# A change to a kernel

A Trainium2 kernel in raw Bass. Each change is traced through the code before it is run; then its result is given, and at the end why.

## The inputs

From the reference program:

~~~python
D_MODEL = 1024
BATCH = 1
SEQ = 512
DEPTH = 1
DEC_BATCH = 8
DEC_SEQ = 1
PAST_LEN = 2048
PAGE_SIZE = 128
HEAD_DIM = 64
MIX_WIDTH = D_MODEL
SGU_GROUPS = (MIX_WIDTH // 2) // HEAD_DIM
ATT_HEADS = (MIX_WIDTH // 2) // HEAD_DIM
SGU_WIDTH = SGU_GROUPS * HEAD_DIM
ATT_WIDTH = ATT_HEADS * HEAD_DIM
PROJ_COLS = 2 * SGU_WIDTH + 3 * ATT_WIDTH
CHUNK = 128
BLOCK = 128
DILATED_PATTERNS = ((128, 1), (512, 4), (2048, 16))
MAX_WINDOW = 2048
ROPE_THETA = 10000.0
N_EXPERT_GROUPS = 4
EXPERTS_PER_GROUP = 8
N_EXPERTS = N_EXPERT_GROUPS * EXPERTS_PER_GROUP
EXPERT_TOP_K = 2
D_EXPERT = 128
EPS = 1e-6
kernel_name = "hybrid_sgu_dilated_attn_hmoe_step"
_drawn_inputs = setup_inputs
def setup_inputs(seed: int = 0) -> dict:
    key = jax.random.key(seed)
    ks = jax.random.split(key, 20)
    f32 = jnp.float32
    nrm = lambda k, shape, scale: jax.random.normal(k, shape, f32) * scale
    buf = min(MAX_WINDOW, PAST_LEN)
    return {
        "x_prompt": nrm(ks[0], (BATCH, SEQ, D_MODEL), 1.0),
        "x_sample": nrm(ks[1], (DEC_BATCH, DEC_SEQ, D_MODEL), 1.0),
        "cache_win_k": nrm(ks[2], (DEPTH, DEC_BATCH, buf, ATT_HEADS, HEAD_DIM), 1.0),
        "cache_win_v": nrm(ks[3], (DEPTH, DEC_BATCH, buf, ATT_HEADS, HEAD_DIM), 1.0),
        "ln1_g": 1.0 + nrm(ks[4], (DEPTH, D_MODEL), 0.02),
        "w_in": nrm(ks[5], (DEPTH, D_MODEL, PROJ_COLS), D_MODEL ** -0.5),
        "sgu_norm_g": 1.0 + nrm(ks[6], (DEPTH, SGU_GROUPS, HEAD_DIM), 0.02),
        "sgu_w": nrm(ks[7], (DEPTH, SGU_GROUPS, CHUNK, CHUNK), CHUNK ** -0.5),
        "sgu_b": 1.0 + nrm(ks[8], (DEPTH, SGU_GROUPS, CHUNK), 0.02),
        "w_out": nrm(ks[9], (DEPTH, MIX_WIDTH, D_MODEL), MIX_WIDTH ** -0.5),
        "ln2_g": 1.0 + nrm(ks[10], (DEPTH, D_MODEL), 0.02),
        "w_router_group": nrm(ks[11], (DEPTH, D_MODEL, N_EXPERT_GROUPS), D_MODEL ** -0.5),
        "b_router_group": nrm(ks[12], (DEPTH, N_EXPERT_GROUPS), 0.01),
        "w_router_expert": nrm(ks[13], (DEPTH, D_MODEL, N_EXPERTS), D_MODEL ** -0.5),
        "b_router_expert": nrm(ks[14], (DEPTH, N_EXPERTS), 0.01),
        "w_gate": nrm(ks[15], (DEPTH, N_EXPERTS, D_MODEL, D_EXPERT), D_MODEL ** -0.5),
        "w_up": nrm(ks[16], (DEPTH, N_EXPERTS, D_MODEL, D_EXPERT), D_MODEL ** -0.5),
        "w_down": nrm(ks[17], (DEPTH, N_EXPERTS, D_EXPERT, D_MODEL), D_EXPERT ** -0.5),
        "lnf_g": 1.0 + nrm(ks[18], (D_MODEL,), 0.02),
    }
def setup_inputs(seed=0):
    import zlib
    import numpy as np
    out = dict(_drawn_inputs(seed))
    spreads = {}
    factors = {'sgu_norm_g': 2.786, 'ln2_g': 2.704, 'b_router_expert': 5.683, 'lnf_g': 2.908}
    for name, (base, spread) in spreads.items():
        noise = np.random.default_rng([zlib.crc32(name.encode()), seed]).standard_normal(out[name].shape)
        drawn = base * np.exp(spread * noise) if base else spread * noise
        out[name] = __import__('jax').numpy.asarray(drawn.astype(out[name].dtype))
    for name, factor in factors.items():
        out[name] = (out[name] * factor).astype(out[name].dtype)
    return out
~~~

## The kernel

This version passes the check below. Parts that the changes do not touch are left out, as marked.

~~~python
from contextlib import ExitStack
import numpy as np
import concourse.bass as bass
from concourse import mybir
F32 = mybir.dt.float32
I32 = mybir.dt.int32
F16 = mybir.dt.float16
ALU = mybir.AluOpType
ACT = mybir.ActivationFunctionType
AX = mybir.AxisListType.X
P = 128
D = 1024
KD = D // P
SEQ = 512
NS = 8
NT = SEQ // P + 1
HEADS, HD = 8, 64
W = HEADS * HD
# ... lines 19 to 29 left out
ROWS = SEQ + NS
# ... lines 31 to 54 left out
def constants():
# ... lines 56 to 78 left out
    for k in range(2):
        for t in range(NT):
            at = C_VAL + 2 * (k * NT + t)
            c[:, at] = t * P + r - FAR
            c[:, at + 1] = k * ROWS + t * P + r - FAR
# ... lines 84 to 124 left out
TASKS = [(i, h) for i in range(4) for h in range(HEADS)]
# ... lines 126 to 134 left out
ROOM = [32 - 4 * (i + 1) for i, h in TASKS]
# ... lines 136 to 145 left out
def fill_of(n):
    return share_of(n + 1) if n + 1 < len(TASKS) else []
# ... lines 148 to 157 left out
TURN_AFTER = {28: ("sgu", 0), 29: ("sgu", 1), 30: ("sgu", 2), 31: ("sgu", 3)}
def build(nc, x_prompt, x_sample, cache_k, cache_v, ln1_g, w_in, sgu_g, sgu_wt, sgu_w, sgu_bt, sgu_b,
          w_out, ln2_g, w_router, b_router, w_gate, w_up, w_down, lnf_g, const,
          y_prompt, y_sample, k_prompt, v_prompt, k_sample, v_sample, sgu_v_sample):
    h2_dram = nc.dram_tensor("h2_rows", (ROWS, D), F32, kind="Internal").ap()
    q_dram = nc.dram_tensor("sample_q", (NS, W), F32, kind="Internal").ap()
    x2_dram = nc.dram_tensor("tokens_between", (ROWS, D), F32, kind="Internal").ap()
    y2_dram = nc.dram_tensor("expert_rows", (2 * ROWS, D), F32, kind="Internal").ap()
    with ExitStack() as ctx:
        def sb(name, shape, dt=F32):
            return ctx.enter_context(nc.sbuf_tensor(name, shape, dt))
        def sem(name):
            return ctx.enter_context(nc.semaphore(name))
# ... lines 171 to 175 left out
        ident = sb("ident", [P, P])
# ... lines 177 to 247 left out
        yrow = cut(wflat, 0, 2, D)
        rows = cut(big, 0, NT, 2, D)
        x_end, gain_end = cut(big, 12288, NT, D), big[:, 12288 + NT * D:12288 + (NT + 1) * D]
        xg = cut(hflat, 0, 2, D)
# ... lines 252 to 262 left out
        gvb = gv[:, 0:W]
# ... lines 264 to 296 left out
        gates_tmp = cut(wflat, 1536, 3, 2 * NT)
        slot_no = wflat[:, 1566:1566 + 2 * NT]
        tab = table.bitcast(I32)
        val_q = [cut(gv[:, :].bitcast(F16), 0, 2 * NT, 2, PAIRS),
                 cut(wflat[:, 0:1536].bitcast(F16), 0, 2 * NT, 2, TOTAL - PAIRS)]
        banks = [ctx.enter_context(nc.psum_tensor(f"bank{i}", [P, 512], F32)) for i in range(8)]
        acc, tp, sbk, ptb, ovb = banks[0:2], banks[2:4], banks[4:6], banks[6], banks[7]
# ... lines 304 to 311 stand in the diff
        v_in = [sem(f"v_in{i}") for i in range(2)]
        squares, h_ready = sem("squares"), sem("h_ready")
        tp_ready, tp_free_a, tp_free_d = sem("tp_ready"), sem("tp_free_scalar"), sem("tp_free_vector")
        turn_high, w_high, w_split, fin_high = sem("turn_high"), sem("w_high"), sem("w_split"), sem("fin_high")
        va_squared, va_sum, va_root = sem("va_squared"), sem("va_sum"), sem("va_root")
        acc_ready, free_d, free_a = sem("acc_ready"), sem("acc_free_vector"), sem("acc_free_scalar")
        q_ready, k_ready = sem("q_ready"), sem("k_ready")
# ... lines 319 to 327 left out
        sample_part, sample_part_copied, sample_sum, small_in = [
            sem(n) for n in ("sample_part", "sample_part_copied", "sample_sum", "small_in")]
        sq2, h2_ready, r_done = sem("sq2"), sem("h2_ready"), sem("router_done")
        gcol_in, wr_scaled, half_ms, times_gain = [sem(n) for n in ("gcol_in", "wr_scaled", "half_ms", "times_gain")]
        rms_inverse, logits_done = sem("rms_inverse"), sem("logits_done")
        h2w = [sem(f"h2_written{t}") for t in range(NT)]
        dv, dv_more = sem("vector_step"), sem("vector_step_more_rounds")
# ... lines 335 to 341 stand in the diff
        gu_in = [sem(f"gate_up_in{i}") for i in range(SLOTS)]
        down_in = [sem(f"down_in{i}") for i in range(SLOTS)]
        gidx_copied, sidx_copied = sem("gidx_copied"), sem("sidx_copied")
        x_landed = [sem(f"x_landed{i}") for i in range(2)]
        y_landed = [sem(f"y_landed{i}") for i in range(2)]
        turned, xt_a, xt_d, gu_done, silu_done, hid_done, hid_turned, hid_copied, down_done, y_a, y_d = [
            sem(n) for n in ("turned", "x_copied_scalar", "x_copied_vector", "gate_up_done", "silu_done", "hid_done",
                             "hid_turned", "hid_copied", "down_done", "y_copied_scalar", "y_copied_vector")]
# ... lines 350 to 356 stand in the diff
        w_out_v = w_out.rearrange("a (k p) n -> (a p) k n", p=P)
        gate_v = [w[0].rearrange("e (p k) f -> p e (k f)", k=KD) for w in (w_gate, w_up)]
        down_v = w_down[0].rearrange("e p n -> p e n")
        yp = y_prompt.rearrange("a (t p) d -> (a t) p d", p=P)
        ys = y_sample.rearrange("b a d -> (b a) d")
        def free_wait(eng, n):
            if n >= 2:
# ... lines 364 to 371 left out
        def dram_rows(table, t):
            return table[t * P:t * P + rows_of(t), :]
        def gate_up_load(sp, j, m):
            sp.dma_start(places[j % SLOTS][:, m], gate_v[m][:, 2 * j:2 * j + 2, :]).then_inc(gu_in[j % SLOTS], 16)
        def down_load(sp, j):
            sp.dma_start(places[j % SLOTS][:, 2], down_v[:, 2 * j:2 * j + 2, :]).then_inc(down_in[j % SLOTS], 16)
        def read_rows(sp, t, k):
# ... lines 379 to 384 stand in the diff
            sp.dma_start(x[:, 0, :], xp[0]).then_inc(x_in[0], 16)
            sp.dma_start(gain[:, :], ln1_g.partition_broadcast(P)).then_inc(gain_in, 16)
            def load_w(n):
                if n == 4:
                    sp.wait_ge(self_s, 1)
                    sp.wait_ge(tp_ready, TURN[("k", NT - 2)] + 1)
                    sp.wait_ge(out_k, 32)
# ... lines 392 to 412 left out
            def load_q(b):
                sp.dma_start(qb[:, b % 2, :], q_dram[b].partition_broadcast(P)).then_inc(kq_in[b % 2], 16)
# ... lines 415 to 421 left out
            load_w(0)
            sp.dma_start(x[0:NS, NT - 1, :], xs).then_inc(x_in[NT - 1], 16)
            for t in range(2, NT - 1):
                sp.dma_start(x[:, t, :], xp[t]).then_inc(x_in[t], 16)
            sp.dma_start(cos[:, :, :], const[:, C_ROPE:C_ROPE + NT * HD].rearrange("p (t n) -> p t n", t=NT)).then_inc(rope_in, 16)
            sp.dma_start(sin[:, :, :], const[:, C_ROPE + NT * HD:C_LTRI].rearrange("p (t n) -> p t n", t=NT)).then_inc(rope_in, 16)
            sp.dma_start(small[:, :], const[:, C_M100:C_END]).then_inc(small_in, 16)
# ... lines 429 to 435 stand in the diff
            by_chunk = w_router.rearrange("p k n -> (p k) n").rearrange("(c p) n -> p c n", p=P)
            sp.dma_start(wr[:, :, :], by_chunk).then_inc(consts_in, 16)
            sp.dma_start(gcol[:, :], ln2_g.rearrange("(c p) -> p c", p=P), allow_slow_non_contiguous=True).then_inc(gcol_in, 16)
            sp.dma_start(rbias[:, :], b_router.partition_broadcast(P)).then_inc(consts_in, 16)
            sp.dma_start(bcol[:, :], sgu_bt).then_inc(consts_in, 16)
            sp.dma_start(w00[:, :], sgu_w.partition_broadcast(NS)).then_inc(consts_in, 16)
            sp.dma_start(b0[:, :], sgu_b.partition_broadcast(NS)).then_inc(consts_in, 16)
# ... lines 443 to 455 left out
            sp.dma_start(wt[:, :, :], sgu_wt).then_inc(wt_in, 16)
# ... lines 457 to 464 left out
            sp.wait_ge(masked_s, len(TASKS))
            sp.wait_ge(s_ready, len(TASKS))
# ... lines 467 to 489 left out
            def store_x(t):
                left(sp, ("out", 2 * t + 1))
                sp.dma_start(dram_rows(x2_dram, t), x[0:rows_of(t), t, :]).then_inc(x_stored, 16)
# ... lines 493 to 497 left out
            sp.wait_ge(x_stored, 16 * NT)
# ... lines 499 to 527 left out
                reload_down(j, j + 1 - SLOTS)
            more = sp.value_load(flag[0:1, 0:1], min_val=0, max_val=1)
            with sp.If(more > 0):
                with sp.Fori(PAIRS, TOTAL - PAIRS + 1, PAIRS) as base:
                    for j in range(PAIRS):
                        reload(base, j)
                for b in range(2):
                    sp.wait_ge(y_landed[b], 8 * TOTAL)
# ... lines 536 to 542 stand in the diff
                for k in range(2):
                    read_rows(sp, t, k)
            for k in range(2):
                for t in BY_PE:
                    read_rows(sp, t, k)
            for i, t in enumerate(LAST_ORDER[:-1]):
                sp.wait_ge(y_ready, i + 1)
                sp.dma_start(yp[t] if t < NT - 1 else ys, x_end[0:rows_of(t), t, :]).then_inc(y_out, 16)
# ... lines 551 to 556 left out
        def _(pool):
# ... lines 558 to 574 left out
            pool.wait_ge(wt_in, 16)
            nc.gpsimd.affine_select(out=wt[:, :, :], in_=wt[:, :, :], compare_op=ALU.is_ge, fill=0.0, base=0,
                                    pattern=[[0, HEADS], [1, P]], channel_multiplier=-1).then_inc(wt_mask, 1)
            pool.wait_ge(va_ready, NT)
            pool.dma_start(sgu_v_sample.rearrange("a b t h d -> (a b t) (h d)"), vn[0:NS, 4, :]).then_inc(out_s, 16)
            left(pool, ("v", NT - 1))
            pool.dma_start(vp, vv[:, 0:4, :]).then_inc(out_v, 16)
            pool.dma_start(v_sample.rearrange("a b t h d -> (a b t) (h d)"), vv[0:NS, 4, :]).then_inc(out_v, 16)
            for at, t in enumerate(OUT_ORDER):
                pool.wait_ge(h2_ready, at + 1)
# ... lines 585 to 591 stand in the diff
            def gather(n, b, first=False):
                if not first:
                    pool.wait_ge(turned, n - 1)
                index = tab[:, n:n + 1] if isinstance(n, int) else idxg[:, b:b + 1]
                if not isinstance(n, int):
# ... lines 597 to 605 stand in the diff
                    nc.gpsimd.tensor_copy(index, tab[:, bass.ds(n + TOTAL, 1)]).then_inc(sidx_copied, 1)
                    pool.wait_ge(sidx_copied, n - (PAIRS - 1))
                pool.wait_ge(y_a, n + 1)
                pool.wait_ge(y_d, n + 1)
                nc.gpsimd.indirect_dma_start(
                    out=y2_dram, out_offset=bass.IndirectOffsetOnAxis(ap=index, axis=0),
                    in_=yrow[:, b, :], in_offset=None,
# ... lines 613 to 619 stand in the diff
                    if j >= 2 or not isinstance(base, int):
                        pool.wait_ge(y_landed[j % 2], base * 8 + 16 * (j // 2))
                    scatter(base + j, j % 2)
                for b in range(2):
                    pool.wait_ge(y_landed[b], base * 8 + 8 * PAIRS)
            work(0)
            pool.wait_ge(flag_ready, 1)
# ... lines 627 to 634 left out
        def _(act):
            act.dma_start(ident[:, :], const[:, C_IDENT:C_IDENT + P]).then_inc(ident_in, 16)
# ... lines 637 to 688 left out
            def copy_entry_part(kind):
                n = ENTRY_PARTS.index(kind)
                act.wait_ge(sample_part, n + 1)
                nc.scalar.activation(entry_partial, (ovb if kind == "va" else sbk[0])[:, :],
# ... lines 693 to 733 left out
            def exps(n):
                width = P * (TASKS[n][0] + 1)
# ... lines 736 to 739 left out
            def copy_pt(n):
                width = P * (TASKS[n][0] + 1)
                act.wait_ge(p_turned, n + 1)
                if n >= 2:
                    act.wait_ge(pv_done, n // 2)
                nc.scalar.activation(pt_sb[:, n % 2, 0:width], ptb[:, 0:width], ACT.Copy).then_inc(pt_copied, 1)
# ... lines 746 to 749 left out
            def turn_head(kind, t):
                act.wait_ge(acc_ready, UNIT[("u", t)] + 1)
                turn_split((kind, t), hT[:, 0, 0:4, cols(t)])
            def copy_part(half):
                n = UNIT[("part", half)]
                act.wait_ge(acc_ready, n + 1)
                nc.scalar.activation(partial[half], acc[n % 2][:, :], ACT.Copy).then_inc(free_a, 1)
            exps(0)
# ... lines 758 to 766 stand in the diff
                    if kind == "part":
                        act.wait_ge(prods, NS)
# ... lines 769 to 778 stand in the diff
                                         accum_out=stat[0:64, 12:13]).then_inc(sexp, 1)
            high_att(NT - 2)
            act.wait_ge(fin_ready, 1)
            nc.scalar.activation(hT[:, 0, 4:8, cols(NT - 1)], fin.rearrange("p (c b) -> p c b", c=4),
                                 ACT.Copy, scale=H_UP).then_inc(fin_high, 1)
            turn_head("sgu", NT - 1)
            split_high(6, 3)
            act.wait_ge(h_ready, NT)
            act.dma_start(gain[:, :], ln2_g.partition_broadcast(P)).then_inc(gain_in, 16)
            def square2(t, half):
# ... lines 789 to 794 left out
                nc.scalar.activation(sbk[half][0:n, :], x[0:n, t, cols_], ACT.Square, scale=D ** -0.5,
# ... lines 796 to 850 left out
            def copy_x(n, b):
                act.wait_ge(half_turned, n + 1)
                nc.scalar.activation(xT[:, b, 0:4, :], sbk[0][:, :].rearrange("p (k c) -> p k c", k=4),
# ... lines 854 to 860 left out
            def copy_y(n, b, first=False):
# ... lines 862 to 864 left out
                nc.scalar.activation(yrow[:, b, 0:512], (acc, tp)[b][0][:, :], ACT.Copy).then_inc(y_a, 1)
            def work(base):
                copy_x(base, 0)
                for j in range(PAIRS):
# ... lines 869 to 871 left out
                    if j >= 1:
                        copy_y(base + (j - 1), (j - 1) % 2, isinstance(base, int) and j <= 2)
# ... lines 874 to 909 left out
        def _(dve):
# ... lines 911 to 933 left out
            dve.wait_ge(gain_in, 16)
# ... lines 935 to 981 left out
            dve.wait_ge(rope_in, 32)
# ... lines 983 to 1006 left out
            def add_mask(n):
                i, h = TASKS[n]
                width = P * (i + 1)
                dve.wait_ge(s_ready, n + 1)
                if n >= 4:
                    dve.wait_ge(p_turned, n - 3)
                V.tensor_tensor_reduce(out=sp_sb[:, n % 4, 0:width], in0=sbk[n % 2][:, 0:width],
                                       in1=mask[:, (3 - i) * P:4 * P], scale=-SCALE, scalar=3.0e38,
                                       op0=ALU.add, op1=ALU.min, accum_out=negm[:, n:n + 1]).then_inc(masked_s, 1)
            def scale_p(n):
                width = P * (TASKS[n][0] + 1)
# ... lines 1018 to 1026 left out
            def va(t):
# ... lines 1028 to 1034 left out
                step(V.reciprocal(y8, r8))
                ins = V.scalar_tensor_tensor(out=inverse_times.rearrange("p (h n) -> p h n", h=HEADS),
                                             in0=z.rearrange("p (h n) -> p h n", h=HEADS), scalar=UNDO,
                                             in1=y8.unsqueeze(2).to_broadcast([n, HEADS, HD]),
                                             op0=ALU.mult, op1=ALU.mult)
                if whole:
                    ins.then_inc(free_d, 1)
                    dve.wait_ge(free_d, evacuated(UNIT[("va", t)])[1])
# ... lines 1043 to 1049 stand in the diff
                    split_low(3, t)
# ... lines 1051 to 1057 stand in the diff
            def g8(v):
                return v.unsqueeze(2).to_broadcast([v.shape[0], HEADS, HD])
            def h8(v):
                return v.rearrange("p (h n) -> p h n", h=HEADS)
            R = NS * HEADS
            def sample_scores():
                dve.wait_ge(st_ready, 1)
# ... lines 1065 to 1071 left out
            def sample_probs():
# ... lines 1073 to 1076 left out
                V.tensor_scalar(diag, ident[0:R, 0:R], sall[:, NPAT * P:], None, ALU.mult).then_inc(sp_ready, 1)
# ... lines 1078 to 1092 left out
                                                  op0=ALU.add, op1=ALU.mult)
                last.then_inc(free_d, 1)
            def low_head(kind, t):
                low((kind, t), hT[:, :, 0:4, cols(t)])
            us, vs_ = uu[0:NS, 4], vn[0:NS, 4]
            tmp8 = sqt[0:NS]
            add_mask(2)
# ... lines 1100 to 1109 stand in the diff
                            left(dve, ("u", NT - 2))
# ... lines 1111 to 1120 stand in the diff
                    dve.wait_ge(consts_in, 112)
                    V.tensor_copy(before_h, ltri[:, :])
                    V.tensor_copy(iota_h[:, 0:CAP], iota[:, 0:CAP])
                    V.tensor_scalar(iota_h[:, CAP:P], iota[:, CAP:P], float(ODD - CAP), None, ALU.add)
                    dve.wait_ge(gcol_in, 16)
                    V.tensor_tensor(wr[:, :, :], wr[:, :, :], gcol[:, :].unsqueeze(2).to_broadcast([P, KD, NG + NE]),
                                    ALU.mult).then_inc(wr_scaled, 1)
                if n == 7:
                    dve.wait_ge(small_in, 16)
                    sample_scores()
                if n == 9:
# ... lines 1132 to 1138 stand in the diff
            V.tensor_tensor(us, us, tmp8, ALU.mult).then_inc(sgu_s_ready, 1)
            dve.wait_ge(sample_pv, 4)
            V.tensor_tensor(h8(masked), h8(tp[0][:, :]), g8(hm2), ALU.mult).then_inc(heads_masked, 1)
            low_att(NT - 2)
            dve.wait_ge(fin_high, 1)
            V.scalar_tensor_tensor(out=hT[:, 1, 4:8, cols(NT - 1)], in0=fin.rearrange("p (c b) -> p c b", c=4),
                                   scalar=H_UP, in1=hT[:, 0, 4:8, cols(NT - 1)],
                                   op0=ALU.mult, op1=ALU.subtract).then_inc(fin_copied, 1)
            low_head("sgu", NT - 1)
# ... lines 1148 to 1184 left out
            dve.wait_ge(gain_in, 32)
# ... lines 1186 to 1298 left out
            for i, t in enumerate(BY_PE):
                for k in range(2):
                    V.tensor_scalar(gate_diag[:, i, k], ident[:, :], gates[:, k, t:t + 1], None, ALU.mult).then_inc(diags_set, 1)
            def copy_x(n, b):
                dve.wait_ge(turned, n + 1)
                V.tensor_copy(xT[:, b, 4:8, :], sbk[1][:, :].rearrange("p (k c) -> p k c", k=4)).then_inc(xt_d, 1)
# ... lines 1305 to 1307 left out
            def copy_y(n, b, first=False):
# ... lines 1309 to 1311 left out
                V.tensor_copy(yrow[:, b, 512:1024], (acc, tp)[b][1][:, :]).then_inc(y_d, 1)
            def work(base):
                copy_x(base, 0)
                for j in range(PAIRS):
# ... lines 1316 to 1318 left out
                    if j >= 1:
                        copy_y(base + (j - 1), (j - 1) % 2, isinstance(base, int) and j <= 2)
                    if EARLY_ROWS <= j + 1 < PAIRS - 1:
                        copy_x(base + (j + 2), j % 2)
                copy_y(base + (PAIRS - 1), 1)
            work(0)
            more = dve.value_load(flag[0:1, 0:1], min_val=0, max_val=1)
            with dve.If(more > 0):
                for b in range(2):
                    dve.wait_ge(y_landed[b], 8 * PAIRS)
# ... lines 1329 to 1335 stand in the diff
                dve.wait_ge(x_in[t], 32)
                dve.wait_ge(rows_in[t], 32)
                step(V.scalar_tensor_tensor(out=xt, in0=rows[0:n, t, 0], scalar=gates[0:n, 0, t:t + 1], in1=xt,
                                            op0=ALU.mult, op1=ALU.add))
                V.scalar_tensor_tensor(out=xt, in0=rows[0:n, t, 1], scalar=gates[0:n, 1, t:t + 1], in1=xt,
                                       op0=ALU.mult, op1=ALU.add).then_inc(mixed, 1)
            def inverse3(t):
# ... lines 1343 to 1346 left out
            def final_norm(t):
                n = rows_of(t)
                v, xt = inverse3(t), x_end[0:n, t, :]
                V.scalar_tensor_tensor(out=xt, in0=xt, scalar=v, in1=gain_end[0:n, :],
                                       op0=ALU.mult, op1=ALU.mult).then_inc(y_ready, 1)
            def final_norm_banks(t, signals):
                v = inverse3(t)
                for half in range(2):
                    at = slice(half * 512, (half + 1) * 512)
                    ins = V.scalar_tensor_tensor(out=x_end[:, t, at], in0=(acc, tp)[BY_PE.index(t)][half][:, :],
# ... lines 1357 to 1363 stand in the diff
            add_rows(2)
            final_norm(0)
            final_norm(2)
            final_norm_banks(1, 1)
            final_norm_banks(3, 2)
        @block.tensor
        def _(pe):
            T = nc.tensor
            def turns(unit, parts):
# ... lines 1373 to 1378 left out
                for c, src in enumerate(parts):
                    ins = T.transpose(tp[bank][:, c * m:(c + 1) * m], src, ident[0:m, 0:m])
# ... lines 1381 to 1383 left out
            def warm_up(count):
                for i in range(count):
                    T.matmul(sbk[1][:, 0:P], ones[:, :], ones[:, :], start=True, stop=True)
            def turn_h(t):
                if t == ENTRY[0]:
                    pe.wait_ge(ident_in, 16)
# ... lines 1390 to 1406 left out
            def three_passes(out, tokens, k, place, columns, rows=None):
                for high_low, part in ((0, 0), (0, 1), (1, 0)):
                    ins = T.matmul(out, (hT if rows is None else rows)[:, high_low, k if rows is None else k - 4, tokens],
# ... lines 1410 to 1421 left out
            def by_quarters(out, group):
                for i, (high_low, part) in enumerate(((0, 0), (0, 1), (1, 0))):
                    for j in range(2):
                        for g in range(4):
                            ins = T.matmul(out[32 * g:32 * g + NS, :], hT[:, high_low, 2 * g + j, SEQ:SEQ + NS],
# ... lines 1427 to 1429 left out
            def entry_part(kind):
# ... lines 1431 to 1436 left out
                by_quarters(ovb if kind == "va" else sbk[0], n).then_inc(sample_part, 1)
            def entry_sum(kind):
# ... lines 1439 to 1446 left out
                T.matmul((tp[0] if kind == "va" else ovb)[0:NS, :], fold, entry_partial,
                         start=True, stop=True).then_inc(sample_sum, 1)
            pe.wait_ge(ones_set, 1)
            for c in range(4):
                for bank in (sbk[0], ovb):
                    T.matmul(bank[:, c * P:(c + 1) * P], ones[:, :], ones[:, :], start=True, stop=True)
# ... lines 1453 to 1474 left out
            def scores(c):
# ... lines 1476 to 1480 left out
                for odd in range(2):
                    r = slice(64 * odd, 64 * odd + 64)
                    T.matmul(sbk[odd][:, 0:P * (i + 1)], qT[r, chunk, i * P:(i + 1) * P],
                             kT[r, chunk, 0:P * (i + 1)], start=True, stop=True).then_inc(s_ready, 1)
            def turn_p(n):
# ... lines 1486 to 1488 left out
                for j in range(TASKS[n][0] + 1):
                    ins = T.transpose(ptb[:, j * P:(j + 1) * P], sp_sb[:, n % 4, j * P:(j + 1) * P], ident[:, :])
                ins.then_inc(p_turned, 1)
            def pv(c):
# ... lines 1493 to 1498 left out
                for j in range(i + 1):
                    for odd in range(2):
                        h = 2 * chunk + odd
                        ins = T.matmul(ovb[64 * odd:64 * odd + 64, chunk * P:(chunk + 1) * P],
# ... lines 1503 to 1506 left out
            def turn_scores():
# ... lines 1508 to 1510 left out
                for p_ in range(NPAT):
                    T.transpose(tp[0][0:R, p_ * P:(p_ + 1) * P], sT[:, p_, :], ident[:, :])
                T.matmul(tp[0][0:R, 384:392], bindT, stat[0:NS, 32:40], start=True, stop=True).then_inc(st_ready, 1)
            def turn_probs():
                pe.wait_ge(sp_ready, 1)
                for p_ in range(NPAT):
                    T.transpose(tp[1][:, p_ * R:(p_ + 1) * R], sall[:, p_ * P:(p_ + 1) * P], ident[0:R, 0:R])
                T.matmul(tp[1][0:NS, NPAT * R:(NPAT + 1) * R], bind, diag, start=True, stop=True).then_inc(stb_ready, 1)
            def sample_values(n):
# ... lines 1520 to 1524 left out
                for p_ in range(NPAT):
                    for g in range(2):
                        rows = 32 * (2 * g + (n + p_) % 2)
                        ins = T.matmul(tp[0][rows:rows + 32, :], ptm[:, p_, g, 32 * n:32 * n + 32], vr[:, g, p_, :],
                                       start=n == 0 and p_ < 2, stop=n == 3 and p_ > 0)
                if n == 0:
                    for g in range(2):
                        ins = T.matmul(tp[0][64 * g:64 * g + 32, :], own[:, 32 * g:32 * g + 32], vv[0:NS, NT - 1, :],
                                       start=False, stop=False)
                ins.then_inc(sample_pv, 1)
            def mix(j):
                u = UNIT[("mix", j)]
                free_wait(pe, u)
                if j == 0:
                    pe.wait_ge(wt_mask, 1)
                    pe.wait_ge(va_ready, NT)
                for g in range(2):
                    ins = T.matmul(acc[u % 2][:, g * 256:(g + 1) * 256], wt[:, 2 * j + g, :],
# ... lines 1543 to 1549 left out
            def quarters_sum(what, unit):
# ... lines 1551 to 1553 left out
                T.matmul(acc[u % 2][0:NS, :], fold, partial[what], start=True, stop=True).then_inc(acc_ready, 1)
            def fill(kind, t, part):
# ... lines 1556 to 1558 left out
                if kind == "sum":
                    pe.wait_ge(consts_in, 112)
# ... lines 1561 to 1572 left out
            def turn_head(kind, t):
                left(pe, ("mix", 3))
                turns((kind, t), quarter(uu[:, t]))
# ... lines 1576 to 1602 left out
            for n in range(len(TASKS)):
                turn_p(n)
                if n == len(TASKS) - 1:
                    project_out(0, 0, range(4))
                if n % 2 == 1 and n + 3 < len(TASKS):
# ... lines 1608 to 1612 left out
                if n in TURN_AFTER:
                    turn_head(*TURN_AFTER[n])
# ... lines 1615 to 1618 left out
            def router(t, half):
# ... lines 1620 to 1628 left out
                for k in range(4 * half, 4 * half + 4):
                    ins = T.matmul((ptb, ovb)[at % 2][0:n, 0:36], src[:, k, 0:n], wr[:, k, :],
# ... lines 1631 to 1638 left out
            for c in range(4):
                ins = T.matmul(fin[:, c * NS:(c + 1) * NS], masked[:, c * P:(c + 1) * P], bind4, start=True, stop=True)
# ... lines 1641 to 1677 left out
            def keep_on(count):
                for i in range(count):
                    T.matmul(sbk[1][:, 0:2 * P], before_h, half_consts[:, :, :], start=True, stop=True)
# ... lines 1681 to 1685 left out
            for k in range(2):
                T.matmul(acc[0][:, 0:NT * NE], before_h, picked[k], start=k == 0, stop=False)
            for t in range(NT - 1):
                later = NT - 1 - t
                for k in range(2):
                    ins = T.matmul(acc[0][:, (t + 1) * NE:NT * NE], ones[:, :],
# ... lines 1692 to 1695 left out
            def table_sums(part, a, b):
                m = b - a
                for kt in range(2 * NT):
# ... lines 1699 to 1703 left out
                    ins = T.matmul(tp[part][:, 0:2 * m], onehot_p[0:n, kt, :], val_q[part][0:n, kt, :, :],
                                   start=kt == 0, stop=kt == 2 * NT - 1)
                ins.then_inc(tabs, 1)
            wait_turned_out(pe, TURNS[-1])
            table_sums(0, 0, PAIRS)
            for a in range(2 * NT):
                ins = T.matmul(acc[1][:, 256:256 + NE], ones[:, :], O[:, a, :], start=a == 0, stop=a == 2 * NT - 1)
# ... lines 1711 to 1722 stand in the diff
            def gate_up(base, j):
                n, b, slot = base + j, j % 2, j % SLOTS
                pe.wait_ge(xt_a, n + 1)
                pe.wait_ge(gu_in[slot], base * (2 * LOADS[slot]) + 32 * (j // SLOTS + 1))
                for k in range(KD):
                    if k == 4:
                        pe.wait_ge(xt_d, n + 1)
                    for e in range(2):
                        ins = T.matmul((ptb, ovb)[b][e * CAP:(e + 1) * CAP, 0:2 * FE], xT[:, b, k, e * CAP:(e + 1) * CAP],
                                       places[slot][:, 0:2, e, k * FE:(k + 1) * FE], start=k == 0, stop=k == KD - 1)
                ins.then_inc(gu_done, 1)
            def turn_hidden(n, b):
                pe.wait_ge(hid_done, n + 1)
                T.transpose((ptb, ovb)[b][:, 2 * FE:2 * FE + P], hid[:, b], ident[:, :]).then_inc(hid_turned, 1)
            def down(base, j):
# ... lines 1738 to 1740 left out
                if j >= 2 or not isinstance(base, int):
                    pe.wait_ge(y_a, n - 1)
                    pe.wait_ge(y_d, n - 1)
                for half in range(2):
                    for e in range(2):
                        ins = T.matmul((acc, tp)[b][half][e * CAP:(e + 1) * CAP, :], hidT[:, b, e * CAP:(e + 1) * CAP],
                                       places[slot][:, 2, e, half * 512:(half + 1) * 512], start=True, stop=True)
                ins.then_inc(down_done, 1)
            def work(base):
                turn_x(base, 0, isinstance(base, int))
                for j in range(PAIRS):
# ... lines 1752 to 1756 left out
                    if isinstance(base, int) and j == 0:
# ... lines 1758 to 1776 left out
            for i, t in enumerate(BY_PE):
                pe.wait_ge(x_in[t], 32)
                for half in range(2):
                    T.matmul((acc, tp)[i][half][:, :], ident[:, :], x_end[:, t, half * 512:(half + 1) * 512],
# ... lines 1781 to 1783 left out
            for k in range(2):
                for i, t in enumerate(BY_PE):
                    pe.wait_ge(rows_in[t] if k == 0 else second_in[i], 16)
                    for half in range(2):
                        ins = T.matmul((acc, tp)[i][half][:, :], gate_diag[:, i, k], rows[:, t, k, half * 512:(half + 1) * 512],
                                       start=False, stop=k == 1)
                        if k == 1:
                            ins.then_inc(rows_gated, 1)
# ... lines 1792 to 1798 stand in the diff
def kernel(**inputs):
    import concourse.bacc as bacc
    from concourse.bass_utils import run_bass_kernel_spmd
    a = {k: np.asarray(v) for k, v in inputs.items()}
    sgu_w = a["sgu_w"][0]
    feeds = {
        "x_prompt": a["x_prompt"], "x_sample": a["x_sample"],
# ... lines 1806 to 1809 left out
        "sgu_bt": a["sgu_b"][0].T, "sgu_b0": a["sgu_b"][0, :, 0],
# ... lines 1811 to 1813 left out
        "w_gate": a["w_gate"], "w_up": a["w_up"], "w_down": a["w_down"], "lnf_g": a["lnf_g"],
# ... lines 1815 to 1831 left out
~~~

## The check

Each version is built for the chip and then run in the instruction-level simulator with its race detector on. The run must end, and the outputs must be finite and agree with the reference within bounds. A version can fail by a data race, a semaphore race, a deadlock, NaN or inf, wrong values, a read of memory that it has not written, or a refusal by the build. The simulator fills memory that was never written with NaN and refuses most reads of bytes that still belong to an earlier tile. The race detector takes semaphore waits and drains, with what follows from them, as order. Queue order serves between TensorE's matmuls and transposes, except in the row-tile case below; on another engine it does not order a compute instruction's write after an earlier compute instruction's read, whatever the distance. It also counts as data races, when nothing orders them, two engines on one PSUM bank and 32-partition quadrant, reads included; two matmuls from different row tiles of one tiling mode into one bank and quadrant; and two Pool instructions in which different Q7 cores both read or both write the same 16 partitions, the cores being counted from each operand's start partition. A wait on an engine's compute instruction covers its earlier compute instructions. Most reads of SBUF or PSUM bytes last written under another tensor's name are refused, padding included.

## Change 1, to the kernel above

~~~diff
--- before.py
+++ after.py
@@ -304,8 +304,8 @@
         fin = ptb[:, 512 - 4 * NS:512]
         x_in = [sem(f"x_in{t}") for t in range(NT)]
         gain_in = sem("gain_in")
-        ident_in, rope_in, mask_in, consts_in, gv_in, wt_in, wt_mask = [
-            sem(n) for n in ("ident_in", "rope_in", "mask_in", "consts_in", "gv_in", "wt_in", "wt_masked")]
+        ident_in, rope_in, mask_in, consts_in, wt_in, wt_mask = [
+            sem(n) for n in ("ident_in", "rope_in", "mask_in", "consts_in", "wt_in", "wt_masked")]
         w_loaded = [[sem(f"w_piece{i}_in_{place}") for i in range(PIECES)] for place in "ab"]
         kq_in = [sem(f"keys_and_q_in{i}") for i in range(2)]
         q_stored = sem("q_stored")
@@ -335,7 +335,7 @@
         gexp_in, gexp, eexp_in, eexp = sem("gexp_in"), sem("gexp"), sem("eexp_in"), sem("eexp")
         picks, ranks, onehots, tabs, tab_ready, flag_ready, cnt_ready = [
             sem(n) for n in ("picks", "ranks", "onehots", "tabs", "tab_ready", "flag_ready", "cnt_ready")]
-        zeroed = sem("zeroed")
+        zeroed, third_landed = sem("zeroed"), sem("third_rows_landed")
         half_turned, slots_ready, onehots_a = sem("half_turned"), sem("slots_ready"), sem("onehots_by_scalar")
         second_in = [sem(f"second_rows_in{i}") for i in range(2)]
         diags_set, rows_gated = sem("diags_set"), sem("rows_gated")
@@ -350,7 +350,7 @@
         out_k, out_v, out_s, y_out = sem("out_k"), sem("out_v"), sem("out_s"), sem("y_out")
         rows_in = [sem(f"rows_in{t}") for t in range(NT)]
         mixed, sq3, y_ready = sem("mixed"), sem("sq3"), sem("y_ready")
-        x_stored, gain_back = sem("x_stored"), sem("gain_back")
+        x_stored = sem("x_stored")
         xp = x_prompt.rearrange("a (t p) d -> (a t) p d", p=P)
         xs = x_sample.rearrange("b a d -> (b a) d")
         w_in_v = w_in.rearrange("a (k p) n -> (a p) k n", p=P)
@@ -379,6 +379,8 @@
             at, n = k * ROWS + t * P, rows_of(t)
             landed = second_in[BY_PE.index(t)] if k == 1 and t in BY_PE else rows_in[t]
             sp.dma_start(rows[0:n, t, k], y2_dram[at:at + n, :]).then_inc(landed, 16)
+        def gathered_rows(n, b):
+            return yrow[:, 1, :] if isinstance(n, int) and n == 2 else xg[:, b, :]
         block = ctx.enter_context(nc.Block())
         @block.sync
         def _(sp):
@@ -429,7 +431,7 @@
             load_k(0)
             load_w(1)
             load_k(1)
-            sp.dma_start(gvb, sgu_g.partition_broadcast(P)).then_inc(gv_in, 16)
+            sp.dma_start(gvb, sgu_g.partition_broadcast(P)).then_inc(mask_in, 16)
             sp.dma_start(mask, const[:, C_MASK:C_MASK + 4 * P]).then_inc(mask_in, 16)
             sp.dma_start(ltri[:, :], const[:, C_LTRI:C_LTRI + P]).then_inc(consts_in, 16)
             sp.dma_start(iota[:, :], const[:, C_IOTA:C_IOTA + TOTAL]).then_inc(consts_in, 16)
@@ -536,7 +538,7 @@
             sp.wait_ge(down_done, PAIRS - 6)
             for t in READ_ORDER:
                 sp.dma_start(x_end[0:rows_of(t), t, :], dram_rows(x2_dram, t)).then_inc(x_in[t], 16)
-            sp.dma_start(gain_end, lnf_g.partition_broadcast(P)).then_inc(gain_back, 16)
+            sp.dma_start(gain_end, lnf_g.partition_broadcast(P)).then_inc(gain_in, 16)
             for b in range(2):
                 sp.wait_ge(y_landed[b], 8 * PAIRS)
             for t in (NT - 1,) + BY_VECTOR:
@@ -585,7 +587,8 @@
                 pool.dma_start(h2_dram[t * P:t * P + rows_of(t), :], h2n[at % 3][0:rows_of(t), :]).then_inc(h2w[t], 16)
             pool.wait_ge(acc_ready, len(UNITS))
             nc.gpsimd.memset(xg[:, :, :], 0.0).then_inc(zeroed, 1)
-            pool.wait_ge(zeroed, 1)
+            nc.gpsimd.memset(yrow[:, 1, :], 0.0).then_inc(zeroed, 1)
+            pool.wait_ge(zeroed, 2)
             for t in range(NT):
                 pool.wait_ge(h2w[t], 16)
             pool.wait_ge(tab_ready, 1)
@@ -597,9 +600,9 @@
                     nc.gpsimd.tensor_copy(index, tab[:, bass.ds(n, 1)]).then_inc(gidx_copied, 1)
                     pool.wait_ge(gidx_copied, n - (PAIRS - 1))
                 nc.gpsimd.indirect_dma_start(
-                    out=xg[:, b, :], out_offset=None, in_=h2_dram,
+                    out=gathered_rows(n, b), out_offset=None, in_=h2_dram,
                     in_offset=bass.IndirectOffsetOnAxis(ap=index, axis=0),
-                    bounds_check=n + (ROWS - 1), oob_is_err=False).then_inc(x_landed[b], 16)
+                    bounds_check=n + (ROWS - 1), oob_is_err=False).then_inc(third_landed if isinstance(n, int) and n == 2 else x_landed[b], 16)
             def scatter(n, b):
                 index = tab[:, n + TOTAL:n + TOTAL + 1] if isinstance(n, int) else idxs[:, b:b + 1]
                 if not isinstance(n, int):
@@ -613,7 +616,7 @@
                     bounds_check=n + (2 * ROWS - 1), oob_is_err=False).then_inc(y_landed[b], 16)
             def work(base):
                 for j in range(4):
-                    gather(base + j, j % 2, isinstance(base, int) and j < 2)
+                    gather(base + j, j % 2, isinstance(base, int) and j < 3)
                 for j in range(PAIRS):
                     if j + 4 < PAIRS:
                         gather(base + (j + 4), j % 2)
@@ -758,9 +761,9 @@
             exps(1)
             copy_unit(("v", 0), vv[:, 0, :])
             for n in range(len(TASKS)):
+                copy_pt(n)
                 if n > 0 and TASKS[n][1] == 0:
                     high_att(TASKS[n][0] - 1)
-                copy_pt(n)
                 if n + 2 < len(TASKS):
                     exps(n + 2)
                 for kind, t in finished_in(n):
@@ -769,10 +772,10 @@
                         copy_part(t)
                     elif kind != "mix":
                         copy_unit((kind, t), (vv if kind == "v" else uu)[0:rows_of(t), t, :])
+                if n in TURN_AFTER:
+                    turn_head(*TURN_AFTER[n])
                 if n in SPLIT_AFTER:
                     split_high(*SPLIT_AFTER[n])
-                if n in TURN_AFTER:
-                    turn_head(*TURN_AFTER[n])
                 if n == 7:
                     act.wait_ge(sall_ready, 1)
                     nc.scalar.activation(sall, sall, ACT.Exp, bias=stat[0:64, 11:12],
@@ -1043,7 +1046,7 @@
                 else:
                     step(ins)
                 V.tensor_tensor(vn[0:n, t], inverse_times, gvb[0:n], ALU.mult).then_inc(va_ready, 1)
-            dve.wait_ge(gv_in, 16)
+            dve.wait_ge(mask_in, 32)
             for t in range(NT):
                 va(t)
                 if t < PIECES:
@@ -1051,7 +1054,7 @@
                 if t == 0:
                     own_scores()
                 elif t == 1:
-                    dve.wait_ge(mask_in, 16)
+                    dve.wait_ge(mask_in, 32)
                     dve.wait_ge(self_s, 1)
                     add_mask(0)
                     add_mask(1)
@@ -1100,10 +1103,10 @@
             scale_p(0)
             scale_p(1)
             for n in range(len(TASKS)):
+                if n + 3 < len(TASKS):
+                    add_mask(n + 3)
                 if n > 0 and TASKS[n][1] == 0:
                     low_att(TASKS[n][0] - 1)
-                if n + 3 < len(TASKS):
-                    add_mask(n + 3)
                 for kind, t in finished_in(n):
                     if kind == "mix":
                         if t == 0:
@@ -1111,10 +1114,10 @@
                         mix(t)
                 if n + 2 < len(TASKS):
                     scale_p(n + 2)
+                if n in TURN_AFTER:
+                    low_head(*TURN_AFTER[n])
                 if n in SPLIT_AFTER:
                     split_low(*SPLIT_AFTER[n])
-                if n in TURN_AFTER:
-                    low_head(*TURN_AFTER[n])
                 if n in (0, 2):
                     sum_prod(6 + n // 2)
                 if n == 12:
@@ -1132,7 +1135,7 @@
                     sample_probs()
                 if n == 11:
                     sample_columns()
-                if n == 14:
+                if n == 18:
                     step(V.tensor_tensor(h8(tmp8), h8(vs_), g8(w00[:, :]), ALU.mult))
                     step(V.tensor_tensor(h8(tmp8), h8(tmp8), g8(b0[:, :]), ALU.add))
             left(dve, ("u", NT - 1))
@@ -1329,7 +1332,7 @@
                 more_tables()
                 with dve.Fori(PAIRS, TOTAL - PAIRS + 1, PAIRS) as base:
                     work(base)
-            dve.wait_ge(gain_back, 16)
+            dve.wait_ge(gain_in, 48)
             def add_rows(t):
                 n = rows_of(t)
                 xt = x_end[0:n, t, :]
@@ -1357,7 +1360,7 @@
                                                  scalar=v, in1=gain_end[:, at], op0=ALU.mult, op1=ALU.mult)
                     if half == 1 or signals == 2:
                         ins.then_inc(y_ready, 1)
-            dve.wait_ge(gain_back, 16)
+            dve.wait_ge(gain_in, 48)
             add_rows(NT - 1)
             add_rows(0)
             final_norm(NT - 1)
@@ -1711,12 +1714,15 @@
             ins.then_inc(cnt_ready, 1)
             keep_on(30)
             def turn_x(n, b, first=False):
-                pe.wait_ge(x_landed[b], gathered(n, b))
+                if isinstance(n, int) and n == 2:
+                    pe.wait_ge(third_landed, 16)
+                else:
+                    pe.wait_ge(x_landed[b], gathered(n, b))
                 if not first:
                     pe.wait_ge(xt_a, n)
                     pe.wait_ge(xt_d, n)
                 for k in range(KD):
-                    ins = T.transpose(sbk[k // 4][:, (k % 4) * P:(k % 4 + 1) * P], xg[:, b, k * P:(k + 1) * P], ident[:, :])
+                    ins = T.transpose(sbk[k // 4][:, (k % 4) * P:(k % 4 + 1) * P], gathered_rows(n, b)[:, k * P:(k + 1) * P], ident[:, :])
                     if k == 3:
                         ins.then_inc(half_turned, 1)
                 ins.then_inc(turned, 1)
@@ -1792,7 +1798,7 @@
 def scattered(n, b):
     return (n - b) * 8
 def gathered(n, b):
-    return (n - b) * 8 + 16
+    return (n - b) * 8 + (16 if b == 1 or isinstance(n, int) and n == 0 else 0)
 LOADS = [len(range(slot, PAIRS, SLOTS)) for slot in range(SLOTS)]
 def last_use(j):
     return SLOTS if j >= SLOTS else j + PAIRS - range(j, PAIRS, SLOTS)[-1]
~~~

### Trace

1. The hunks, in order.
- `gv_in` is removed. The `gvb` load now increments `mask_in`, and both DVE waits on it become 32.
- `third_landed` is added beside `zeroed`.
- `gain_back` is removed. The `gain_end` load increments `gain_in`, and the last DVE waits become 48.
- `gathered_rows` returns `yrow[:, 1, :]` for static n == 2 and `xg[:, b, :]` otherwise.
- Pool gains `memset(yrow[:, 1, :])`, and its `zeroed` wait becomes 2.
- Gather 2 writes `yrow[:, 1]`, increments `third_landed`, and skips its wait on `turned`.
- In the ACT task loop `copy_pt` moves ahead of `high_att`, and `turn_head` ahead of `split_high`.
- In the DVE task loop `add_mask` moves ahead of `low_att`, `low_head` ahead of `split_low`, and the `tmp8` steps move from n == 14 to n == 18.
- `turn_x` waits on `third_landed` and reads `yrow[:, 1]` for n == 2. `gathered` drops 16 for b == 0 after n == 0.

2. `mask_in`: can one increment stand in for the other? The two loads give 16 + 16 = 32, and both printed waits ask for 32, the full total. Neither wait can pass on a partial count. The second wait is redundant but harmless. This closes at `dve.wait_ge(mask_in, 32)`.

3. `gain_in`: the increments are ln1 on SP (16), ln2 on ACT (32), and lnf on SP (48). Could the lnf load meet the wait for 32? SP issues it after `sp.wait_ge(down_done, PAIRS - 6)`. An expert matmul needs x tiles that DVE itself copies in `copy_x`, and that comes after `dve.wait_ge(gain_in, 32)` in DVE's stream. So lnf starts only after the wait for 32 has passed. The ln2 load comes after `act.wait_ge(h_ready, NT)`; whether every h row follows the wait for 16 is in lines left out, and this change does not alter it. The wait for 48 is the total.

4. Counts of `x_landed`. On b == 0 the increments now come from gathers 0, 4, 6, 8 and so on.
- n = 0 gives 16.
- n = 4 gives 4*8 + 0 = 32, the second increment.
- n = 14 gives 112, the seventh.
- With PAIRS = 16 (32 experts, two per pair), dynamic n = 16 gives 128, the eighth.

On b == 1, n = 1 gives 16, n = 3 gives 32 and n = 15 gives 128, as before. Gather 4 into `xg[:, 0]` waits `turned` >= 3, so the turn of n = 0 is complete. These counts agree.

5. Lifetime of `yrow[:, 1]` as a gather destination. The next writer is `copy_y` for n = 1, b = 1: ACT takes the first half and DVE the second, after the down matmul of pair 1. PE must read the rows of n = 2 before those copies. The order inside PE's `work` is left out (lines 1752 to 1756), so this part rests open. The scatter of pair 1 follows `y_a` and `y_d`, so it reads the later bytes.

6. The new memset: what else lives in its bytes? `yrow = cut(wflat, 0, 2, D)` with D = 1024 makes `yrow[:, 1]` the `wflat` columns 1024 to 2047. Other printed views of `wflat` are:
- `gates_tmp = cut(wflat, 1536, 3, 2 * NT)`, with NT = 5, holds 30 columns, 1536 to 1565.
- `slot_no = wflat[:, 1566:1566 + 2 * NT]` holds columns 1566 to 1575.
- `val_q[1]` lies within columns 0 to 1535.

The units agree, since 1536 + 30 = 1566 is where `slot_no` starts. All of `gates_tmp` and `slot_no` therefore lies inside the region the memset clears.

7. When does the memset run relative to the routing work? Pool's sequence is `pool.wait_ge(acc_ready, len(UNITS))`, the memset of `xg`, the memset of `yrow[:, 1, :]`, `pool.wait_ge(zeroed, 2)`, the `h2w` waits, then `pool.wait_ge(tab_ready, 1)`. The last gates in front of the memset are `h2_ready` for all tiles and `acc_ready`, which say that projections and h2 rows are done. Gates and slot numbers are likely produced at or after that point. They feed the tables that `tab_ready` announces, and that wait comes after the memset.

Could routing code have finished with those columns before the memset? No: neither gate of the memset reports anything of the gates or the slot numbers. Could it start only after the memset? That needs a wait through which DVE learns, directly or through another engine, that the memset is complete, such as one for the second `zeroed` increment or for something that Pool signals after its own wait on it. The printed waits on `zeroed` are Pool's own, and no hunk adds one elsewhere. An unchanged hidden wait for 1 would cover only the `xg` memset. The semaphores that Pool raises before `tab_ready` in the printed lines (`h2w`, `out_v`, `out_s`, `wt_mask`) all belong to instructions ahead of the memset.

8. Does the old code escape this? Before, the first writes of `yrow` were the expert results, which need gathers, which need `tab_ready`; the gate and slot scratch had served the tables by then. The old memset touched only `xg`, in `hflat`. The new one opens a Pool write against the writes and reads of `gates_tmp` and `slot_no` with no semaphore between them. The Trainium skill's overview says that engines run in parallel and meet only through semaphores, so elapsed time orders nothing. If the clear lands between a write and its use, gates or slots also become zero.

9. The reordered attention loops. At n = 8, `add_mask(11)` needs `s_ready` 12, given by `scores(5)`, and `p_turned` 8, given by turn 7. Neither needs `low_att(0)`. `copy_pt(8)` needs `p_turned` 9 and `pv_done` 4. Turn 8 uses `scale_p(8)` from DVE's trip 6, and `pv_done` 4 is the pair of tasks 6 and 7. No cycle shows in the printed lines. ACT and DVE swap the head turns and the splits alike, for n of 29 to 31; the bodies of `split_high` and `split_low` are left out.

10. The move to n == 18: the `consts_in` wait for 112 is at n == 12, ahead of it, and `tmp8` is used only after the loop. Both steps stay on DVE with `step` around them. The hidden users of `sqt` cannot be checked.

11. Merging semaphores and the gather counts close. The fault is the memset of `yrow[:, 1, :]`, which shares `wflat` columns 1536 to 1575 with the routing scratch and runs before `pool.wait_ge(tab_ready, 1)`. The absence of order holds on every schedule, while zeroed gates or slots depend on timing. The race detector is expected to report the Pool write against a routing access first, as a data race.

Verdict before the run: it fails with a data race (chance of passing: 6 in 100).

### Result

The version passed the check.

## Why change 1 passed

A near version failed with a semaphore race:

~~~text
SemaphoreRace: PE (I-4915) waits for semaphore $226 x_landed0 >= 16, which can be met by Pool (I-511) (incremented it to 16) and also by Pool (I-517) (incremented it to 32): on hardware the wait may pass after either.
~~~

From that version to this one (the hunks that bear on the fault; 13 others are left out):

~~~diff
--- before.py
+++ after.py
@@ -336,5 +336,5 @@
         picks, ranks, onehots, tabs, tab_ready, flag_ready, cnt_ready = [
             sem(n) for n in ("picks", "ranks", "onehots", "tabs", "tab_ready", "flag_ready", "cnt_ready")]
-        zeroed = sem("zeroed")
+        zeroed, third_landed = sem("zeroed"), sem("third_rows_landed")
         half_turned, slots_ready, onehots_a = sem("half_turned"), sem("slots_ready"), sem("onehots_by_scalar")
         second_in = [sem(f"second_rows_in{i}") for i in range(2)]
@@ -603,5 +603,5 @@
                     out=gathered_rows(n, b), out_offset=None, in_=h2_dram,
                     in_offset=bass.IndirectOffsetOnAxis(ap=index, axis=0),
-                    bounds_check=n + (ROWS - 1), oob_is_err=False).then_inc(x_landed[b], 16)
+                    bounds_check=n + (ROWS - 1), oob_is_err=False).then_inc(third_landed if isinstance(n, int) and n == 2 else x_landed[b], 16)
             def scatter(n, b):
                 index = tab[:, n + TOTAL:n + TOTAL + 1] if isinstance(n, int) else idxs[:, b:b + 1]
@@ -1715,5 +1715,8 @@
             keep_on(30)
             def turn_x(n, b, first=False):
-                pe.wait_ge(x_landed[b], gathered(n, b))
+                if isinstance(n, int) and n == 2:
+                    pe.wait_ge(third_landed, 16)
+                else:
+                    pe.wait_ge(x_landed[b], gathered(n, b))
                 if not first:
                     pe.wait_ge(xt_a, n)
@@ -1796,5 +1799,5 @@
     return (n - b) * 8
 def gathered(n, b):
-    return (n - b) * 8 + 16
+    return (n - b) * 8 + (16 if b == 1 or isinstance(n, int) and n == 0 else 0)
 LOADS = [len(range(slot, PAIRS, SLOTS)) for slot in range(SLOTS)]
 def last_use(j):
~~~

The easiest break is the early gather. With `j < 3`, gather 2 skips `pool.wait_ge(turned, n - 1)`, so gathers 0 and 2 can both be in flight.

In the near version both incremented `x_landed[0]`. PE's wait for 16 could therefore be met by either, which fits the message's increments to 16 and 32. The message prints only instruction ids, so taking them as gathers 0 and 2 is likely rather than stated.

The passing lines send gather 2 to its own semaphore: `third_landed if isinstance(n, int) and n == 2 else x_landed[b]`, matched by `pe.wait_ge(third_landed, 16)`. The next increment of `x_landed[0]` is then gather 4, which waits for `turned >= 3`. By then PE has passed its wait for 16 and turned rows 0, 1 and 2. `gathered` gives 32 for n = 4 and 128 for n = 16, matching one increment fewer on that semaphore.

The deciding rule is in the message. The Trainium skill's DMA page agrees: two DMAs in flight on one semaphore can fill each other's count, so each in-flight slot needs its own. Before the change, `turned >= 1` held gather 2 back until row tile 0 had been turned.

On a chip. No chip run of this version is shown, and a pass in the simulator leaves that open.

The trace in hindsight. Steps 7, 8 and 11 went wrong. Step 6 rightly showed that `gates_tmp` and `slot_no` share `wflat` columns with `yrow[:, 1, :]`. Step 7 then assumed those views feed the tables announced by `tab_ready`, step 8 built on that, and step 11 called the missing order certain on every schedule. No printed line writes either view before `tab_ready`.

The printed DVE code suggests another use: `dve.wait_ge(y_landed[b], 8 * PAIRS)` stands directly before `more_tables()`. That wait suits scratch which reuses `yrow` after the scatters, so overflow-only use is likely; the body is not printed. The passing version has the suspected memset, and the run reported no race. The printed hunks of the near version's diff do not touch it either.

Step 4 did the useful work with `turned >= 3` for gather 4, and step 11 was right that the gather counts close. Step 5 left the overwrite open, though the printed `copy_x` waits, `half_turned` and `turned` at 3 for n = 2, bear on it.

To carry over. When a DMA is released earlier by dropping its wait, check whether an earlier DMA on the same semaphore may still be in flight with its wait unmet, and follow both counts. When aliased scratch looks unordered, find the line that writes it before calling a race.
